# A change to a kernel

A Trainium2 kernel in raw Bass. Each change is traced through the code before it is run; then its result is given, and at the end why.

## The inputs

From the reference program:

~~~python
D_MODEL = 1024
BATCH = 1
SEQ = 256
DEPTH = 2
MLSTM_HEADS = 4
MLSTM_DQK = 64
MLSTM_DV = 128
MLSTM_CHUNK = 64
CONV_WIDTH = 4
MOBA_HEADS = 4
MOBA_DH = 64
MOBA_BLOCK = 256
MOBA_TOPK = 3
MOBA_Q_BLOCK = 64
ROPE_THETA = 500000.0
PARTIAL_ROPE_DIM = MOBA_DH // 4
MLA_HEADS = 4
MLA_NOPE = 64
MLA_ROPE = 32
MLA_DV = 64
MLA_Q_LORA = 384
MLA_KV_LORA = 256
MLA_ROPE_THETA = 10000.0
ATTN_Q_BLOCK = 128
D_FF = 4 * D_MODEL
NORM_EPS = 1e-6
MLSTM_WIDTH = MLSTM_HEADS * MLSTM_DV
MOBA_WIDTH = MOBA_HEADS * MOBA_DH
MLA_WIDTH = MLA_HEADS * MLA_DV
MIX_WIDTH = MLSTM_WIDTH + MOBA_WIDTH + MLA_WIDTH
MLA_QK_DIM = MLA_NOPE + MLA_ROPE
IN_SPLITS = (
    2 * MLSTM_HEADS * MLSTM_DQK,
    MLSTM_WIDTH,
    MLSTM_WIDTH,
    MLSTM_HEADS,
    MLSTM_HEADS,
    3 * MOBA_WIDTH,
    MLA_Q_LORA,
    MLA_KV_LORA,
    MLA_ROPE,
)
D_IN = sum(IN_SPLITS)
A_WIDTH = 512
A_CONV = 3
B_WIDTH = 512
B_CONV = 31
C_HEADS = 8
C_HEAD_DIM = 64
IDX_HEADS = 8
IDX_DIM = 32
TOPK_MAX = 256
TOP_E = 2
def setup_inputs(seed=0):
    out = dict(first_inputs(seed))
    for name, value in second_inputs(seed + 1).items():
        if name != "x":
            out[name + "_2"] = value
    return out
def setup_inputs(seed=0):
    import zlib
    import numpy as np
    out = dict(_drawn_inputs(seed))
    spreads = {}
    factors = {'conv_b': 8.0,
     'b_igate': 64.0,
     'g_mix_norm': 2.704,
     'g_mlstm_out': 6.334,
     'g_moba_q': 5.941,
     'g_moba_k': 5.526,
     'g_moba_out': 5.818,
     'g_cq': 5.977,
     'g_ckv': 4.89,
     'g_mla_q': 5.21,
     'g_mla_k': 7.344,
     'g_mla_out': 5.309,
     'g_mlp_norm': 2.908,
     'ab_conv_b_bias_2': 19.157,
     'ab_ln_g_2': 30.289,
     'ab_ln_b_2': 64.0,
     'diff_lam_2': 4.14,
     'diff_norm_g_2': 193.389,
     'moe_br_g_2': 63.632,
     'moe_br_e_2': 64.0,
     'rel_bias_2': 6.165,
     'norm_g_2': 3.954,
     'ada_b_2': 5.875,
     'moe_wr_g_2': 4.009,
     'moe_wr_e_2': 3.972,
     'moe_w_gate_2': 3.697,
     'moe_w_up_2': 3.445,
     'moe_w_down_2': 3.444}
    for name, (base, spread) in spreads.items():
        noise = np.random.default_rng([zlib.crc32(name.encode()), seed]).standard_normal(out[name].shape)
        drawn = base * np.exp(spread * noise) if base else spread * noise
        out[name] = jnp.asarray(drawn.astype(out[name].dtype))
    for name, factor in factors.items():
        out[name] = (out[name] * factor).astype(out[name].dtype)
    return out
~~~

## The kernel

This version passes the check below. Parts that the changes do not touch are left out, as marked.

~~~python
from contextlib import ExitStack
import numpy as np
import concourse.bass as bass
from concourse import mybir
F32 = mybir.dt.float32
I32 = mybir.dt.int32
ALU = mybir.AluOpType
ACT = mybir.ActivationFunctionType
AX_X = mybir.AxisListType.X
P = 128
S, TT = 256, 2
D, DT = 1024, 8
# ... lines 13 to 30 left out
JOB = {n: i for i, n in enumerate(JOBS)}
STATS = [("norm", [(0, 2, D)]), ("moba", [(0, 16, 64)]), ("lora", [(0, 2, 384), (2, 2, 256)]), ("mla", [(0, 16, 96)]),
         ("moba_out", [(0, 8, 64)]), ("mlstm_out", [(0, 8, 128)]), ("mla_out", [(0, 8, 64)]), ("post", [(0, 2, D)])]
STAT = {n: i for i, (n, _) in enumerate(STATS)}
# ... lines 35 to 42 left out
JOB2 = {n: i for i, n in enumerate(JOBS2)}
# ... lines 44 to 61 left out
class Counter:
    def __init__(self, eng, sem):
        self.eng, self.sem, self.base, self.n, self.waited = eng, sem, 0, 0, 0
# ... lines 65 to 67 left out
    def wait(self):
        if self.n > self.waited:
            self.eng.wait_ge(self.sem, self.base + self.n)
            self.waited = self.n
    def start(self, base):
        self.base, self.n, self.waited = base, 0, 0
# ... lines 74 to 82 left out
def first_and_second_block(nc, a, out, stop=None, dbg=None):
# ... lines 84 to 88 left out
    with ctx:
        bank = ctx.enter_context(nc.psum_tensor("bank", [P, 8, 512], F32))
        ring = sb("ring", [P, 6, UNIT])
        xres = sb("xres", [P, TT, D])
        xn = sb("xn", [P, TT, D])
# ... lines 94 to 99 left out
        earlier = sb("earlier", [P, P])
# ... lines 101 to 121 left out
        at = [0]
        def take(n, place=None):
            if place is None:
                place = at[0]
                at[0] += n
                assert at[0] <= WORK, at[0]
# ... lines 128 to 138 left out
        base_l = at[0]
# ... lines 140 to 142 left out
        base_a = at[0]
# ... lines 144 to 208 left out
        def unit_done(l, p):
            first, p = (0, p + UNITS1) if p < 0 else (1, p)
# ... lines 211 to 215 left out
            if kind == "up":
                return "up_filled", 16 * (l + first) + 2 * u + 2
            return ("down_half", 4 * (l + first)) if u == 7 else ("down_done", 7 * (l + first) + u + 1)
        bias = work[:, 0:6144].rearrange("p (h t n) -> p h t n", h=12, t=TT)
# ... lines 220 to 225 left out
        gm = work[:, 7776:7808].rearrange("p (i d) -> p i d", i=4)
# ... lines 227 to 229 left out
        def region(at, n, **kw):
            assert ph + at + n <= WORK
            return work[:, ph + at:ph + at + n]
# ... lines 233 to 239 left out
        mixT = xn[:, :, :].rearrange("p t d -> p (t d)").rearrange("p (c s) -> p c s", c=DT)
        dg_ab3 = xn[:, 1, :].rearrange("p (d n) -> p d n", d=DT)
        rowsA = region(0, 128)
        rowsB = region(128, 128)
        xeT = region(0, 2048).rearrange("p (d n) -> p d n", d=DT)
        pick = region(2048, 512).rearrange("p (t n) -> p t n", t=TT)
# ... lines 246 to 283 left out
        lnsq = misc[:, 300:301]
        qiT = region(2048, 2048).rearrange("p (h s) -> p h s", h=8)
        qkC = ring[:, 4, :].rearrange("p (h s) -> p h s", h=16)
        qkD = ring[:, 5, :].rearrange("p (h s) -> p h s", h=16)
        fin_g = hT[:, 0:4, :].rearrange("p k s -> p (k s)")
        out_sb = xn
        posr = gbc2[:, 256:512]
        posq = misc[:, 370:372]
        with_i = gbc2[:, 0:256]
        s2 = {n: sem(n + "_2") for n in (
            "rows_in", "rows_ps", "cols_done", "small_in", "cols_ready", "pos_ready", "job_filled", "job_drained", "xd_act", "xd_dve", "xn_scaled", "rbias_ready", "xT_filled", "xT_act", "xT_dve", "out_half", "stat_ready", "rstd_ready", "diag_ready", "gate_row_filled", "gate_row_drained",
            "u_ready", "uc_ready", "zb_ready", "zb_tanh", "y_ready", "uq_ready", "out_filled", "x_done",
            "rel_used", "scores", "masked", "exp_done", "pt_filled", "pt_drained", "x_half", "cd_ready", "od_filled", "lam_exp", "o_ready", "final_in", "moe_small_in")}
        landed2 = [sem(f"landed2_{i}") for i in range(6)]
        landed3 = [sem(f"landed3_{i}") for i in range(CD_RING)]
        sM = {n: sem(f"{n}_m") for n in (
            "logits_ps", "exp_in", "exp_out", "sel_ready", "rank_ps", "passes_ready", "zero_ready", "own_loop", "p_ready", "pickg_ready", "gathered",
            "xt_drained", "g_filled", "u_filled", "tanh_done", "g_free", "a_ready", "at_filled", "at_drained",
            "pg_filled", "pg_drained", "y_filled", "y_drained", "last_scatter")}
        landedM = [sem(f"landed_m{j}") for j in range(6)]
        moe_w = [a[n].rearrange("l e (p k) n -> l e p k n", k=DT) for n in ("moe_w_gate_2", "moe_w_up_2")] + [
            a["moe_w_down_2"].rearrange("l e (p k) n -> l e p k n", k=4)]
# ... lines 306 to 311 stand in the diff
        @block.sync
        def _(sp):
            sp.dma_start(xres[:, :, :], a["x"].rearrange("a (t p) d -> p (a t) d", p=P)).then_inc(s["x_in"], 16)
            sp.sem_inc(s["x_done"], 2)
            def layer_rows(l):
                for r, n, src in ((R_MIX, 8, a["g_mix_norm"].rearrange("l (r p) -> l r p", p=P)),
                                  (R_MLP, 8, a["g_mlp_norm"].rearrange("l (r p) -> l r p", p=P)),
                                  (R_CW, 16, a["conv_w"].rearrange("l w (r p) -> l (w r) p", p=P)),
                                  (R_CB, 4, a["conv_b"].rearrange("l (r p) -> l r p", p=P)),
                                  (R_GCQ, 3, a["g_cq"].rearrange("l (r p) -> l r p", p=P)),
                                  (R_GCKV, 2, a["g_ckv"].rearrange("l (r p) -> l r p", p=P)),
                                  (R_GOUT, 4, a["g_mlstm_out"]),
                                  (R_GOUT + 4, 2, a["g_moba_out"].rearrange("l (r a) d -> l r (a d)", a=2)),
                                  (R_GOUT + 6, 2, a["g_mla_out"].rearrange("l (r a) d -> l r (a d)", a=2))):
                    sp.dma_start(rowsC[r:r + n, :], src[l]).then_inc(s["layer_rows_in"], 16)
            def layer_small(l):
                with nc.allow_non_contiguous_dma("small vectors"):
                    for c, n, name in ((0, 64, "g_moba_q"), (64, 64, "g_moba_k"), (128, 96, "g_mla_q"), (224, 96, "g_mla_k")):
                        sp.dma_start(gbc[:, c:c + n], a[name].unsqueeze(1)[l].broadcast_to([P, n])).then_inc(s["layer_small_in"], 16)
                    for c, name in ((0, "b_igate"), (1, "b_fgate")):
                        sp.dma_start(bif[:, c:c + 1], a[name].unsqueeze(2)[l]).then_inc(s["layer_small_in"], 16)
                    if l == 0:
# ... lines 334 to 350 left out
            for l in range(L1):
# ... lines 352 to 356 left out
                for i, (kind, u) in enumerate(MLP_ORDER):
# ... lines 358 to 414 left out
            def moe_pairs(i, it0, first):
                m = sM
                with sp.Fori(first, PAIRS) as pr:
                    it = it0 + pr
                    for kind, (name, value) in enumerate((("g_filled", it + 1), ("u_filled", it + 1), ("y_filled", 2 * it + 2))):
                        sp.wait_ge(m[name], value)
                        stand(sp, s["passed"])
                        for e in range(2):
                            moe_load(i, 2 * pr + e, kind, 3 * e + kind)
# ... lines 424 to 426 left out
            def moe_stream(i, before):
                m = sM
                moe_pairs(i, before * PAIRS, 1)
                sp.wait_ge(m["passes_ready"], i + 1)
                n = sp.value_load(passes_i[i][0:1, 0:1], min_val=1, max_val=4)
                with sp.If(n > 1):
                    with sp.Fori(1, n) as q:
                        moe_pairs(i, (q + before) * PAIRS, 0)
# ... lines 435 to 474 left out
        def _(pool):
# ... lines 476 to 478 left out
            own.do(pool.affine_select(out=ident[:, :], in_=ident[:, :], compare_op=ALU.not_equal, fill=1.0, base=0,
# ... lines 480 to 490 left out
            for i, (_, parts) in enumerate(STATS):
# ... lines 492 to 500 left out
            own.do(pool.affine_select(out=qmask[:, P:S], in_=qmask[:, P:S], compare_op=ALU.is_ge, fill=NEG, base=0,
                                      pattern=[[-1, P]], channel_multiplier=1))
            for c in (0, 2):
                own.do(pool.affine_select(out=smask[:, c * P:c * P + P], in_=smask[:, c * P:c * P + P], compare_op=ALU.is_ge, fill=NEG,
                                          base=0, pattern=[[1, P]], channel_multiplier=-1))
            own.do(pool.affine_select(out=earlier[:, :], in_=earlier[:, :], compare_op=ALU.is_gt, fill=0.0, base=0,
                                      pattern=[[1, P]], channel_multiplier=-1))
            own.do(pool.affine_select(out=pickh[:, :, :], in_=pickh[:, :, :], compare_op=ALU.is_equal, fill=0.0, base=0,
                                      pattern=[[-1, HM], [0, P]], channel_multiplier=1))
            own.do(pool.iota(slot_no[:, :], pattern=[[1, SLOTS]], base=0, channel_multiplier=0, allow_small_or_imprecise_dtypes=True))
# ... lines 511 to 513 left out
            base = own.n
# ... lines 515 to 524 left out
            for l in range(L1):
                own.start(base + l * CHAIN)
# ... lines 527 to 533 left out
            own.start(base + L1 * CHAIN)
            pool.wait_ge(s["x_done"], 5)
            own.do(pool.iota(bno, pattern=[[1, BUCKETS]], base=0, channel_multiplier=0, allow_small_or_imprecise_dtypes=True))
# ... lines 537 to 546 left out
            for n, (cols, width) in enumerate(STATS2):
# ... lines 548 to 555 left out
        def _(pe):
# ... lines 557 to 570 left out
            def transposes(l, names, src, dst_cols):
                for i, nm in enumerate(names):
# ... lines 573 to 584 left out
            def scores(g, q, kf, plan, after=()):
                for i, heads in enumerate(plan):
# ... lines 587 to 594 left out
            def p_transposes(g0, plan):
                for i, heads in enumerate(plan):
# ... lines 597 to 600 left out
            def values(g0, plan, v, out_of):
                pe.wait_ge(s["pt_drained"], g0 + len(plan))
                for i, heads in enumerate(plan):
# ... lines 604 to 664 left out
            for l in range(L1):
# ... lines 666 to 758 left out
                transposes(l, ["mix0", "mix1", "mix2"], lambda c, t: xn[:, t, c * P:c * P + P], 6)
# ... lines 760 to 778 left out
                for c in (6, 7):
                    for t in range(TT):
                        last = pe.transpose(B(4)[:, (c % 2) * S + t * P:(c % 2) * S + t * P + P], xn[:, t, c * P:c * P + P], ident[:, :])
# ... lines 782 to 787 left out
                for i, (kind, u) in enumerate(MLP_ORDER):
# ... lines 789 to 811 left out
            def transposes2(names, src):
                for i, nm in enumerate(names):
# ... lines 814 to 823 left out
            def norm2(nth):
                for t in range(TT):
                    pe.wait_ge(s2["xd_act" if t == 0 else "xd_dve"], nth // 2 + 1)
                    turn(t, lambda c: xn[:, t, c * P:c * P + P])
# ... lines 828 to 830 left out
            def features(names, w, nth=None, first=0):
                for i, nm in enumerate(names, first):
# ... lines 833 to 839 left out
            def gate_row(names, n):
                pe.wait_ge(s2["diag_ready"], n)
                for i, nm in enumerate(names):
# ... lines 843 to 883 left out
            def moe(i, nth, before):
# ... lines 885 to 896 left out
                def clear(banks):
                    for b in banks:
                        pe.matmul(B(b), zeros, hT[:, 0:2, :].rearrange("p k s -> p (k s)"), start=True, stop=True, skip_group_check=True)
                pe.wait_ge(m["zero_ready"], i + 1)
                clear((3,))
                pe.wait_ge(m["exp_in"], 2 * i + 1)
                clear((0, 1, 2))
                pe.wait_ge(m["sel_ready"], i + 1)
                pe.matmul(B(5)[:, 0:NE], earlier[:, :], sel_e[:, 0, :], start=True, stop=True)
                pe.matmul(B(5)[:, NE:2 * NE], ones[:, :], sel_e[:, 0, :], start=True, stop=False)
                pe.matmul(B(5)[:, NE:2 * NE], earlier[:, :], sel_e[:, 1, :], start=False, stop=True).then_inc(m["rank_ps"], 1)
                pe.matmul(B(4)[:, 0:NE], ones[:, :], sel_e[:, 0, :], start=True, stop=False)
                pe.matmul(B(4)[:, 0:NE], ones[:, :], sel_e[:, 1, :], start=False, stop=True).then_inc(m["rank_ps"], 1)
                pe.wait_ge(s2["gate_row_drained"], i + 1)
                if i == 0:
                    pe.sem_inc(m["g_filled"], 1)
                    pe.sem_inc(m["pg_filled"], 1)
                    pe.sem_inc(m["u_filled"], 1)
                    pe.sem_inc(m["y_filled"], 2)
                pe.wait_ge(m["passes_ready"], i + 1)
                n = pe.value_load(passes_i[i][0:1, 0:1], min_val=1, max_val=4)
                X, T, G, U = B(4), B(5), B(6), B(7)
                wslot = [ring[:, j, :].rearrange("p (k n) -> p k n", k=4 if j % 3 == 2 else DT) for j in range(6)]
                def gather(piece, b):
                    for d in (2 * piece, 2 * piece + 1):
# ... lines 922 to 927 stand in the diff
                            drained(hf)
                        last = pe.matmul(B(2 * t + hf), pgT[:, t * P:t * P + P], ye[:, 512 * hf:512 * hf + 512], start=False, stop=True,
                                         skip_group_check=True)
                        if ends:
                            last.then_inc(m["last_scatter"], 1)
                def product(b, x, w, k, kk, c0):
                    for e in range(2):
# ... lines 935 to 941 stand in the diff
                        pe.wait_ge(m["y_drained"], 2 * pr + 1 + c)
# ... lines 943 to 950 stand in the diff
                    for t in range(TT):
                        last = pe.transpose(X[:, t * P:t * P + P], pickg[:, t, P * j:P * j + P], ident[:, :])
                    last.then_inc(m["pg_filled"], 1)
                def hidden_turned(pr):
                    pe.wait_ge(m["a_ready"], pr + 1)
                    for k in range(4):
                        last = pe.transpose(T[:, k * P:k * P + P], aa[:, k:k + 4 * P - 3:4], ident[:, :])
                    last.then_inc(m["at_filled"], 1)
                def down(pr, hf):
                    if hf == 0:
                        pe.wait_ge(m["at_drained"], pr + 1)
                        for c in (2, 5):
                            pe.wait_ge(landedM[c], 16 * pr + 16)
# ... lines 964 to 973 stand in the diff
                        scatter(1)
                        if j == 0:
# ... lines 976 to 989 stand in the diff
                    it0 = (q + before) * QUADS
# ... lines 991 to 1001 stand in the diff
                return n
            def gate_row_b45(i):
                pe.wait_ge(s2["diag_ready"], 2 * i + 2)
                for b in range(2):
                    for d in range(4):
                        last = pe.matmul(B(6 + b)[:, d * P:d * P + P], ones[:, :], dg_m[:, 4 * b + d, :], start=True, stop=True)
                last.then_inc(s2["gate_row_filled"], 1)
            n0 = moe(0, 1, 0)
            norm2(2)
            pe.wait_ge(s2["x_done"], 2)
            def cd_unit(j):
                pe.wait_ge(landed3[j % CD_RING], 16 * (j // CD_RING + 1))
                return wide2(j, COLS_OF_CD[j][1], DT, CD_RING)
            w = cd_unit(0)
            features(["qi"], w, 2)
            b = job2("ki")
            for k in range(DT):
                pe.matmul(b[0:32, 0:S], w[:, k, 256:288], hT[:, k, :], start=(k == 0), stop=(k == DT - 1))
            for t in range(TT):
                for k in range(DT):
                    last = pe.matmul(b[:, S + 8 * t:S + 8 * t + 8], hT[:, k, t * P:t * P + P], w[:, k, 288:296], start=(k == 0), stop=(k == DT - 1))
# ... lines 1023 to 1036 left out
            def projection(name, unit):
                if name[0] == "v":
                    natural2(name, cd_unit(unit))
                else:
                    features([name], cd_unit(unit), first=int(name[-1]))
            def scores2(g):
                q, kf = ((lambda h: qkC[0:64, 4 * g + h, :], lambda h: qkC[0:64, 8 + 4 * g + h, :]) if g < 2 else
                         (lambda h: qkD[0:64, 2 * h + g - 2, :], lambda h: qkD[0:64, 8 + 2 * h + g - 2, :]))
                for i, heads in enumerate(FULL):
                    if g > 0:
                        pe.wait_ge(s2["pt_drained"], 4 * (g - 1) + i + 1)
                    for c, (h, t, _) in enumerate(heads):
# ... lines 1049 to 1079 left out
            def mixed(q):
                b = job2("cm%d" % q)
                if q < 2:
                    pe.wait_ge(s2["cd_ready"], 2)
                    for c in range(2 * q, 2 * q + 2):
                        for t in range(TT):
                            last = pe.transpose(b[:, (c % 2) * S + t * P:(c % 2) * S + t * P + P], xn[:, t, c * P:c * P + P], ident[:, :])
                else:
                    t = q - 2
                    pe.wait_ge(s2["cd_ready"], 3 + t)
                    for c in range(4):
                        last = pe.transpose(b[:, c * P:c * P + P], xn[:, t, (4 + c) * P:(4 + c) * P + P], ident[:, :])
# ... lines 1092 to 1127 left out
        def _(act):
            own = Counter(act, s["act_own"])
            act.sem_inc(s["up_square"], 2)
            def drain(l, name, *copies):
                act.wait_ge(s["job_filled"], NJ * l + JOB[name] + 1)
                b = B(JOB[name] % 4)
                for i, (o, view, kw) in enumerate(copies):
# ... lines 1135 to 1137 left out
            def drain_cols(l, names, dst, col, n=DT):
                for i, nm in enumerate(names):
                    act.wait_ge(s["job_filled"], NJ * l + JOB[nm] + 1)
                    b = B(JOB[nm] % 4)
                    for c in range(2 * i, min(2 * i + 2, n)):
                        ins = act.activation(dst[:, c, :], b[:, (c % 2) * S:(c % 2) * S + S], ACT.Copy, scale=colsC[:, col + c:col + c + 1])
# ... lines 1144 to 1146 left out
            def exps(g0, plan):
                for i, heads in enumerate(plan):
                    act.wait_ge(s["masked"], g0 + i + 1)
                    col = 0
                    for j, (h, t, kts) in enumerate(heads):
                        n = P * len(kts)
                        ins = act.activation(sc[:, i, col:col + n], sc[:, i, col:col + n], ACT.Exp, bias=nmx[:, i, j:j + 1],
# ... lines 1154 to 1160 left out
            base = own.n
# ... lines 1162 to 1165 left out
            def raw_drains(use, col):
                for i in (0, 2):
                    act.wait_ge(s["xT_filled"], 4 * use + i + 1)
                    for c in (2 * i, 2 * i + 1):
                        ins = act.activation(hT[:, c, :], B(4 + i)[:, (c % 2) * S:(c % 2) * S + S], ACT.Copy, scale=colsC[:, col + c:col + c + 1])
                    ins.then_inc(s["xT_act"], 1)
            def first_columns():
# ... lines 1173 to 1176 left out
                act.activation(stat[:, 7, 0:DT], cond[:, :], ACT.Tanh, scale=0.5).then_inc(s["cond_act"], 1)
# ... lines 1178 to 1180 left out
            for l in range(L1):
                own.start(base + l * CHAIN)
# ... lines 1183 to 1192 left out
                def rest(u, n, t):
                    drain(l, "r%d%d" % (u, t), (qkv[:, t, 512 * u:512 * u + n], lambda b: b[:, 0:n], {"scale": r_col(t)}))
# ... lines 1195 to 1198 left out
                act.activation(cv2[:, :, :], cv[:, :, :], ACT.Tanh, scale=0.5).then_inc(s["conv_tanh"], 1)
# ... lines 1200 to 1202 left out
                act.activation(rows[2], rows[2], ACT.Ln, bias=1.0).then_inc(s["gate_log"], 1)
# ... lines 1204 to 1206 left out
                act.activation(rows[6], rows[6], ACT.Exp, scale=-1.0).then_inc(s["rows_exp"], 1)
# ... lines 1208 to 1214 left out
                for h in range(HM):
                    g = mls[:, h, :]
                    act.activation(g[:, 0:S], g[:, 0:S], ACT.Exp, bias=gcol[:, 0, h:h + 1])
                    ins = act.activation(g[:, S:3 * P], g[:, S:3 * P], ACT.Exp, bias=gcol[:, 1, h:h + 1])
# ... lines 1219 to 1221 left out
                for t in range(TT):
                    drain(l, "v%d" % t, (vext[:, t, :, 0:DV], lambda b: b[:, :].rearrange("p (h v) -> p h v", h=HM), {"scale": r_col(t)}))
# ... lines 1224 to 1231 left out
                for t in range(TT):
                    if t == 0:
                        act.wait_ge(s["diag_r"], l + 1)
                    drain(l, "o%d" % t, (og[:, t, :], lambda b: b[:, :], {"func": ACT.Tanh, "scale": half_r[:, t:t + 1]}))
# ... lines 1236 to 1241 left out
                for c in (6, 7):
                    ins = act.activation(hT[:, c, :], B(4)[:, (c % 2) * S:(c % 2) * S + S], ACT.Copy, scale=colsC[:, R_GOUT + c:R_GOUT + c + 1])
# ... lines 1244 to 1264 left out
            def norm_drains(nth):
                sh = modc[:, nth // 2, 24 * (nth % 2):24 * (nth % 2) + 8]
                for q in (0, 2):
                    act.wait_ge(s2["xT_filled"], 4 * nth + q + 1)
                    for c in (2 * q, 2 * q + 1):
                        ins = act.activation(hT[:, c, :], B(4 + q)[:, (c % 2) * S:(c % 2) * S + S], ACT.Identity, scale=gm[:, nth, c:c + 1], bias=sh[:, c:c + 1])
# ... lines 1271 to 1277 left out
            def scaled_first(nth):
                k = NORM_STAT[nth]
                act.wait_ge(s2["rstd_ready"], k + 1)
                act.activation(xn[:, 0, :], xres[:, 0, :], ACT.Copy, scale=rstd[:, k % len(STATS), 0:1]).then_inc(s2["xd_act"], 1)
            def scaled_for_gather(i):
                for t in range(TT):
                    k = NORM_STAT[2 * i + 1] + t
                    act.wait_ge(s2["rstd_ready"], k + 1)
                    ins = act.activation(xn[:, t, :].rearrange("p (d n) -> p d n", d=DT), xres[:, t, :].rearrange("p (n d) -> p d n", d=DT), ACT.Copy,
                                         scale=rstd[:, k % len(STATS), 0:1])
# ... lines 1288 to 1293 left out
            for j, u in enumerate(AB_ORDER):
                for i in range(2):
                    b = j2("ab%d" % (2 * j + i))
                    out2(act.activation(abx[u][:, 2 * i:2 * i + 2, :], two(b), ACT.Tanh if u == 4 else ACT.Copy, scale=0.5 if u >= 3 else 1.0))
# ... lines 1298 to 1307 left out
            out2(act.activation(var, B(OWN_BANK["ln_var"])[:, 0:S], ACT.Sqrt, scale=1.0 / 512, bias=lnsq))
            for c in range(4):
                act.wait_ge(s2["zb_ready"], c + 1)
                act.activation(abx[4][:, c, :], abx[3][:, c, :], ACT.Tanh, bias=half_cols[:, 4 + c:5 + c]).then_inc(s2["zb_tanh"], 1)
            def moe(i, before):
                m = sM
                raw_drains(i)
                for d in range(DT):
                    ins = act.activation(dg_m[:, d, :], ident[:, :], ACT.Copy, scale=modc[:, i, 40 + d:41 + d])
                ins.then_inc(s2["diag_ready"], 1)
                scaled_for_gather(i)
                act.wait_ge(s2["gate_row_filled"], i + 1)
                for b in range(2):
                    ins = act.activation(gbc2[:, 512 * b:512 * b + 512], B(6 + b), ACT.Copy)
                ins.then_inc(s2["gate_row_drained"], 1)
                act.wait_ge(m["exp_in"], 2 * i + 1)
                act.activation(fx[:, :, 0:4], fx[:, :, 0:4], ACT.Exp).then_inc(m["exp_out"], 1)
                act.wait_ge(m["exp_in"], 2 * i + 2)
                act.activation(rsm[:, 8:10], rsm[:, 8:10], ACT.Exp).then_inc(m["exp_out"], 1)
                if i == 0:
                    act.sem_inc(m["y_drained"], 2)
                    act.sem_inc(m["pg_drained"], 1)
                act.wait_ge(m["passes_ready"], i + 1)
# ... lines 1331 to 1342 stand in the diff
                    act.activation(th, G, ACT.Tanh, scale=0.5).then_inc(m["tanh_done"], 1)
                def gates_turned(pr):
                    act.wait_ge(m["pg_filled"], pr + 2)
                    act.activation(pgT, X[:, 0:2 * P], ACT.Copy).then_inc(m["pg_drained"], 1)
                def hidden_turned(pr):
                    act.wait_ge(m["at_filled"], pr + 1)
                    act.activation(aTe[:, :, :], T.rearrange("p (k n) -> p k n", k=4), ACT.Copy).then_inc(m["at_drained"], 1)
# ... lines 1350 to 1372 stand in the diff
                act.wait_ge(s2["x_half"], 2 * i + 2)
                act.activation(region(0, 1024), xres[:, 0, :], ACT.Square, accum_out=stat[:, k % len(STATS), 0:1]).then_inc(s2["stat_ready"], 1)
            n0 = moe(0, 0)
            first_squares(0)
            scaled_first(2)
            norm_drains(2)
            b = j2("qi")
            for r in range(4):
                ins = act.activation(qiT[0:32, r:r + 5:4, :], two(b)[32 * r:32 * r + 32], ACT.Copy)
            out2(ins)
            b = j2("ki")
            act.activation(kiT[0:32, :], b[0:32, 0:S], ACT.Copy)
            out2(act.activation(wix[:, :, :], b[:, S:S + 16].rearrange("p (t h) -> p t h", t=TT), ACT.Copy))
            def relevance(h):
                b = j2("rel%d" % h)
                if h >= 4:
                    act.wait_ge(s2["rel_used"], h - 3)
                out2(act.activation(sc4[:, h % 4, :], b, ACT.Relu))
            def projected(name):
                b = j2(name)
                i, half = "cd".index(name[1]), int(name[2])
                if name[0] == "v":
                    out2(act.activation(vcd[:, i, half, :], b, ACT.Copy))
                    return
                dst, first = (qkC, qkD)[i], 8 * "qk".index(name[0]) + 4 * half
                act.activation(dst[0:64, first:first + 3:2, :], two(b)[0:64], ACT.Copy)
                out2(act.activation(dst[0:64, first + 1:first + 4:2, :], two(b)[64:128], ACT.Copy))
            def exponents(g):
                for i, heads in enumerate(FULL):
                    act.wait_ge(s2["masked"], 4 * g + i + 1)
                    for c, (h, t, _) in enumerate(heads):
                        ins = act.activation(sc4[:, i, c * S:c * S + S], sc4[:, i, c * S:c * S + S], ACT.Exp, bias=nmx[:, i, c:c + 1],
# ... lines 1405 to 1410 left out
            def values_c(g):
                b = j2("oc%d" % g)
                out2(act.activation(xn[:, :, 256 * g:256 * g + 256], b.rearrange("p (t n) -> p t n", t=TT), ACT.Copy))
# ... lines 1414 to 1436 left out
            for t in range(TT):
                b = j2("od0%d" % t)
                out2(act.activation(xn[:, t, 512:1024], b, ACT.Copy))
# ... lines 1440 to 1444 left out
            for t in range(TT):
                name = "cm%d" % (2 + t)
                act.wait_ge(s2["job_filled"], JOB2[name] + 1)
                out2(act.activation(hT[:, 4:8, t * P:t * P + P], B(OWN_BANK[name]).rearrange("p (c n) -> p c n", c=4), ACT.Copy, scale=dcol))
# ... lines 1449 to 1451 left out
        def _(dve):
            own = Counter(dve, s["dve_own"])
            do, wait = own.do, own.wait
            def norm_rows(l, name, view, width, tiles):
                i = STAT[name]
                n = len(tiles)
                for k, (src, w) in enumerate(view):
# ... lines 1459 to 1471 left out
            def full_squares(l, name):
                col = stat[:, STAT[name], :]
                wait()
                for t in range(TT):
                    ins = dve.tensor_tensor_reduce(xn[:, t, :], xres[:, t, :], xres[:, t, :], 1.0, 0.0, ALU.mult, ALU.add, col[:, t:t + 1])
# ... lines 1477 to 1510 left out
            def logits(g0, plan, scale, mask):
                for i, heads in enumerate(plan):
# ... lines 1513 to 1517 left out
                    do(dve.scalar_tensor_tensor(dst, view, scale, mask(i, heads, n), ALU.mult, ALU.add))
# ... lines 1519 to 1543 left out
            base = own.n
# ... lines 1545 to 1554 left out
            def turned_drains(nth):
                sh = modc[:, nth // 2, 24 * (nth % 2):24 * (nth % 2) + 8]
                for q in (1, 3):
                    dve.wait_ge(s2["xT_filled"], 4 * nth + q + 1)
                    for c in (2 * q, 2 * q + 1):
                        ins = dve.tensor_scalar(hT[:, c, :], B(4 + q)[:, (c % 2) * S:(c % 2) * S + S], gm[:, nth, c:c + 1], sh[:, c:c + 1], ALU.mult, ALU.add)
# ... lines 1561 to 1573 left out
            def updated(n, filled, scratch, after, between=None, act_squares=False):
                r = []
                for t in range(TT):
                    done = s2["x_half" if t == 0 else "x_done"]
                    halves = [slice(0, 512), slice(512, 1024)] if t == 1 or act_squares else [slice(0, 1024)]
                    for hf, c in enumerate(halves):
# ... lines 1580 to 1586 left out
                    ins.then_inc(done, 1)
                    dve.wait_ge(done, n)
# ... lines 1589 to 1605 left out
            def scaled_second(r):
                dve.tensor_scalar(xn[:, 1, :], xres[:, 1, :], r[1](), None, ALU.mult).then_inc(s2["xd_dve"], 1)
            def second_columns():
                dve.wait_ge(s2["cols_done"], 1)
                for i in range(4):
                    g = colsA[:, A_NORM + 8 * i:A_NORM + 8 * i + 8] if i % 2 == 0 else norm_p[:, i // 2, :]
                    do(dve.scalar_tensor_tensor(gm[:, i, :], modc[:, i // 2, 24 * (i % 2) + 8:24 * (i % 2) + 16], 1.0, g, ALU.add, ALU.mult))
# ... lines 1613 to 1618 left out
            def first_tables():
# ... lines 1620 to 1627 left out
                T = [trig[:, i, :, :] for i in range(8)]
                do(dve.tensor_tensor(T[1], T[0], spread(posn[:, :], 2, 24), ALU.mult))
                wait()
                do(dve.tensor_scalar(T[2], T[1], 1.0 / (2 * np.pi), None, ALU.mult))
                wait()
                do(dve.tensor_scalar(T[3], T[2], ROUND, None, ALU.add))
                wait()
                do(dve.tensor_scalar(T[2], T[3], ROUND, None, ALU.subtract))
                wait()
                for c, (src, dst) in zip((TWO_PI_A, TWO_PI_B, TWO_PI_C), ((1, 3), (3, 4), (4, 3))):
                    do(dve.scalar_tensor_tensor(T[dst], T[2], -c, T[src], ALU.mult, ALU.add))
                    wait()
                do(dve.tensor_scalar(T[4], T[3], 3.1415925, -3.1415925, ALU.min, ALU.max))
                wait()
                do(dve.scalar_tensor_tensor(T[2], T[4], -1.0, T[4], ALU.mult, ALU.max))
                wait()
                dve.tensor_scalar(T[5], T[2], -1.0, float(np.pi / 2), ALU.mult, ALU.add).then_inc(s["trig_dve"], 1)
# ... lines 1645 to 1651 left out
            for l in range(L1):
                own.start(base + l * CHAIN)
# ... lines 1654 to 1728 left out
                for i, (c, w) in enumerate(((CQ, 384), (CKV, 256))):
# ... lines 1730 to 1738 left out
                for i, (c, w) in enumerate(((CQ, 384), (CKV, 256))):
# ... lines 1740 to 1746 left out
                mo = heads_of(xn, 512, 4, 64)
# ... lines 1748 to 1774 left out
                for t in range(TT):
                    ins = dve.tensor_tensor(xn[:, t, 0:512].rearrange("p (h v) -> p h v", h=HM), num[:, :, t, 0:DV], spread(drec[:, :, t], 2, DV), ALU.mult)
# ... lines 1777 to 1782 left out
                hm = heads_of(xn, 0, HM, DV)
# ... lines 1784 to 1788 left out
                dve.scalar_tensor_tensor(xn[:, :, 0:512], og[:, :, :], 1.0, xn[:, :, 0:512], ALU.add, ALU.mult).then_inc(s["heads_ready"], 1)
                logits(6 * l + 3, CAUSAL, 96 ** -0.5, causal)
                ml = heads_of(xn, 768, 4, 64)
# ... lines 1792 to 1849 left out
                for t in range(TT):
# ... lines 1851 to 1862 left out
                    if l == L1 - 1:
                        r[t] = squared(t, xn[:, t, :])
# ... lines 1865 to 1867 left out
            own.start(base + L1 * CHAIN)
# ... lines 1869 to 1887 left out
            for k, thr in enumerate(THRESHOLDS):
# ... lines 1889 to 1891 left out
            for h in range(12):
                do(dve.tensor_copy(bias[:, h, :, :], cmask[:, :, :]))
# ... lines 1894 to 1900 left out
            def conv(dst, src, taps, first, last, col, bias_col):
                for w in range(first, last):
# ... lines 1903 to 1920 left out
            conv_b = lambda first, last: conv(abx[3], pb, 31, first, last, lambda w, c: colsB[:, 4 * w + c:4 * w + c + 1],
# ... lines 1922 to 1955 left out
            def router(i):
                dve.wait_ge(s2["moe_small_in"], 64 * i + 64)
                sh, g = modc[:, i, 24:32], gm[:, 2 * i + 1, :]
                do(dve.tensor_tensor(rprod, wr[:, :, :], spread(sh, 2, 36), ALU.mult))
# ... lines 1960 to 1974 left out
            def moe(i, with_bias, before):
# ... lines 1976 to 2039 left out
                X, T, G, U = B(4), B(5), B(6), B(7)
                def picks(run, dst, first, gated):
                    for t in range(TT):
                        for e in range(4):
                            c = slice(SLOTS * e, SLOTS * e + SLOTS)
                            r1 = rk[:, t, bass.ds(first + e, 1)]
                            if gated:
                                run(dve.tensor_scalar(dst[:, t, c], slotp, r1, gg[:, t, bass.ds(first + e, 1)], ALU.is_equal, ALU.mult))
                            else:
                                run(dve.tensor_scalar(dst[:, t, c], slotp, r1, None, ALU.is_equal))
                for t in range(TT):
                    do(dve.tensor_tensor(pick[:, t, :].rearrange("p (e n) -> p e n", e=4), spread(slotp, 1, 4), spread(rk[:, t, 0:4], 2, SLOTS), ALU.is_equal))
                wait()
                dve.sem_inc(m["p_ready"], 1)
                n = dve.value_load(passes_i[i][0:1, 0:1], min_val=1, max_val=4)
                def bias_of(bk, h0, h1):
                    if with_bias:
                        if h0 == 0:
                            mo.wait()
                            mo.do(dve.tensor_scalar(mask_b, bkt, bcmp[:, bass.ds(bk, 1)], None, ALU.is_equal))
                            mo.wait()
                        for h in range(h0, h1):
                            mo.do(dve.scalar_tensor_tensor(fl(bias[:, h]), mask_b, rbt[:, bass.ds(12 * bk + h, 1)], fl(bias[:, h]), ALU.mult, ALU.add))
                def gated(pr):
                    dve.wait_ge(m["tanh_done"], pr + 1)
                    dve.scalar_tensor_tensor(zz, th, 1.0, G, ALU.add, ALU.mult).then_inc(m["g_free"], 1)
                def upped(pr):
                    mo.wait()
# ... lines 2068 to 2074 stand in the diff
                    mo.wait()
                    dve.sem_inc(m["pickg_ready"], 1)
                    bias_of(4 * qd, 0, 6)
                    gated(2 * it)
# ... lines 2079 to 2085 stand in the diff
                    bias_of(4 * qd + 1, 0, 12)
                    gated(2 * it + 1)
                    bias_of(4 * qd + 2, 0, 6)
                    upped(2 * it + 1)
                    bias_of(4 * qd + 2, 6, 12)
                    bias_of(4 * qd + 3, 0, 12)
                    mo.wait()
                    dve.sem_inc(m["own_loop"], MCHAIN - mo.n)
# ... lines 2094 to 2106 stand in the diff
                dve.wait_ge(s2["gate_row_drained"], i + 1)
                updated(2 * i + 2, lambda t, hf: dve.wait_ge(m["last_scatter"], 4 * i + 2 * t + hf + 1), scratch,
                        scaled_second if i == 0 else finished, None, True)
                return n
            def finished(r):
                dve.wait_ge(s2["final_in"], 16)
                for t in range(TT):
                    dve.scalar_tensor_tensor(out_sb[:, t, :], xres[:, t, :], r[t](), fin_g, ALU.mult, ALU.mult).then_inc(s2["o_ready"], 1)
            n0 = moe(0, True, 0)
            turned_drains(2)
            for h in range(8):
                drained("rel%d" % h)
                for t in range(TT):
                    src, w = sc4[:, h % 4, S * t:S * t + S], wix[:, t, h:h + 1]
                    if h == 0:
                        ins = dve.tensor_scalar(isc[:, t, :], src, w, None, ALU.mult)
                    else:
                        ins = dve.scalar_tensor_tensor(isc[:, t, :], src, w, isc[:, t, :], ALU.mult, ALU.add)
                    if t == 0:
                        do(ins)
                wait()
# ... lines 2128 to 2143 left out
            def softmax(g):
                for i, heads in enumerate(FULL):
# ... lines 2146 to 2151 left out
                    do(dve.scalar_tensor_tensor(dst, B(4 + i).rearrange("p (h n) -> p h n", h=2), 64 ** -0.5, bias[:, hb:hb + 2, t, :], ALU.mult, ALU.add))
# ... lines 2153 to 2161 left out
            def divided(g):
                drained("oc%d" % g if g < 2 else "od01")
                v, width = (heads_of(xn, 256 * g, 4, 64), 64) if g < 2 else (heads_of(xn, 512, 4, 128), 128)
# ... lines 2165 to 2183 left out
            def normed(t):
                v = xn[:, t, 512:1024].rearrange("p (h d) -> p h d", h=4)
                dve.tensor_tensor(v, v, spread(r[t](), 2, 128), ALU.mult).then_inc(s2["cd_ready"], 1)
            for t in range(TT):
                dve.wait_ge(s2["od_filled"], t + 1)
                for h in range(4):
                    o = xn[:, t, 512 + 128 * h:640 + 128 * h]
# ... lines 2191 to 2196 left out
                for h in range(4):
                    o = xn[:, t, 512 + 128 * h:640 + 128 * h]
# ... lines 2199 to 2230 left out
~~~

## The check

Each version is built for the chip and then run in the instruction-level simulator with its race detector on. The run must end, and the outputs must be finite and agree with the reference within bounds. A version can fail by a data race, a semaphore race, a deadlock, NaN or inf, wrong values, a read of memory that it has not written, or a refusal by the build. The simulator fills memory that was never written with NaN and refuses most reads of bytes that still belong to an earlier tile.

## Change 1, to the kernel above

~~~diff
--- before.py
+++ after.py
@@ -306,6 +306,7 @@
         MCHAIN = 80
         PAIRS = NE // 2
         QUADS = NE // 4
+        XT_PASS = 4 * QUADS + 4
         def wide2(j, n, k=DT, slots=6):
             return ring[:, j % slots, 0:k * n].rearrange("p (k n) -> p k n", k=k)
         block = ctx.enter_context(nc.Block())
@@ -922,6 +923,15 @@
                         for t in range(TT):
                             last = pe.matmul(b[:, (d % 2) * S:(d % 2) * S + S], xn[:, t, d * P:d * P + P], pick[:, t, :], start=(t == 0), stop=(t == TT - 1))
                     last.then_inc(m["gathered"], 1)
+                def gather_pair(j, xt, banks):
+                    for piece, b in enumerate(banks):
+                        if piece >= 2 and j == 1:
+                            pe.wait_ge(m["xt_drained"], xt + piece - 1)
+                        for d in (2 * piece, 2 * piece + 1):
+                            for t in range(TT):
+                                last = pe.matmul(b[:, (d % 2) * P:(d % 2) * P + P], xn[:, t, d * P:d * P + P], pick[:, t, P * j:P * j + P],
+                                                 start=(t == 0), stop=(t == TT - 1))
+                        last.then_inc(m["gathered"], 1)
                 def scatter(t, ends=False, drained=None):
                     for hf in range(2):
                         if drained is not None:
@@ -935,7 +945,7 @@
                         h = slice(SLOTS * e, SLOTS * e + SLOTS)
                         last = pe.matmul(b[h, :], x[:, k, h], w[e][:, k, c0:c0 + 512], start=(k == 0), stop=(k == kk - 1))
                     return last
-                def hidden(it, j):
+                def hidden(it, j, xt):
                     pr = 2 * it + j
                     x = xeT[:, :, P * j:P * j + P]
                     for b, c, name in ((G, 0, "g_filled"), (U, 1, "u_filled")):
@@ -943,8 +953,8 @@
                         pe.wait_ge(landedM[c], 16 * pr + 16)
                         pe.wait_ge(landedM[c + 3], 16 * pr + 16)
                         for k in range(DT):
-                            if c == 0 and j == 0 and k % 2 == 0:
-                                pe.wait_ge(m["xt_drained"], 4 * it + 1 + k // 2)
+                            if c == 0 and k % 2 == 0:
+                                pe.wait_ge(m["xt_drained"], xt + 1 + k // 2)
                             last = product(b, x, (wslot[c], wslot[c + 3]), k, DT, 0)
                         last.then_inc(m[name], 1)
                 def gates_turned(it, j):
@@ -964,10 +974,10 @@
                     for k in range(4):
                         last = product((G, U)[hf], aTe, (wslot[2], wslot[5]), k, 4, 512 * hf)
                     last.then_inc(m["y_filled"], 1)
-                def quad(it, more):
+                def quad(it, xt, more, first=False):
                     for j in range(2):
                         pr = 2 * it + j
-                        hidden(it, j)
+                        hidden(it, j, xt + 4 if first and j == 1 else xt)
                         pe.wait_ge(m["pg_drained"], pr + 1)
                         scatter(0)
                         hidden_turned(pr)
@@ -976,14 +986,18 @@
                             pe.wait_ge(m["pickg_ready"], it + 1)
                         gates_turned(it, j)
                         down(pr, 0)
+                        if first and j == 0:
+                            pe.wait_ge(m["pg_drained"], pr + 2)
+                            gather_pair(1, xt + 4, (X, T, X, T))
                         if more and j == 1:
+                            done = xt + (8 if first else 4)
                             pe.wait_ge(m["p_ready"], it + 2 + i)
                             pe.wait_ge(m["pg_drained"], pr + 2)
                             gather(0, X)
                             gather(1, T)
-                            pe.wait_ge(m["xt_drained"], 4 * it + 5)
+                            pe.wait_ge(m["xt_drained"], done + 1)
                             gather(2, X)
-                            pe.wait_ge(m["xt_drained"], 4 * it + 6)
+                            pe.wait_ge(m["xt_drained"], done + 2)
                             gather(3, T)
                         down(pr, 1)
                 with pe.Fori(0, n) as q:
@@ -991,11 +1005,12 @@
                     pe.wait_ge(m["p_ready"], it0 + 1 + i)
                     pe.wait_ge(s2["xn_scaled"], i + 1)
                     pe.wait_ge(m["y_drained"], 2 * PAIRS * (q + before) + 2)
-                    for piece, b in enumerate((G, U, X, T)):
-                        gather(piece, b)
-                    with pe.Fori(0, QUADS - 1) as qd:
-                        quad((q + before) * QUADS + qd, True)
-                    quad((q + before) * QUADS + QUADS - 1, False)
+                    xt0 = (q + before) * XT_PASS
+                    gather_pair(0, xt0, (G, U, X, T))
+                    quad(it0, xt0, True, True)
+                    with pe.Fori(1, QUADS - 1) as qd:
+                        quad((q + before) * QUADS + qd, (q + before) * XT_PASS + 4 + 4 * qd, True)
+                    quad((q + before) * QUADS + QUADS - 1, xt0 + 4 * QUADS, False)
                 pe.wait_ge(m["pg_drained"], PAIRS * (n + before) + 1)
                 scatter(0, True, lambda hf: pe.wait_ge(m["y_drained"], 2 * PAIRS * (n + before) + 1 + hf))
                 scatter(1, True)
@@ -1331,12 +1346,15 @@
                 n = act.value_load(passes_i[i][0:1, 0:1], min_val=1, max_val=4)
                 sh = modc[:, i, 24:32]
                 X, T, G, U = B(4), B(5), B(6), B(7)
-                def gathered(it, piece, b):
-                    act.wait_ge(m["gathered"], 4 * it + piece + 1)
+                def gathered(xt, piece, b, x, n):
+                    act.wait_ge(m["gathered"], xt + piece + 1)
                     for d in (2 * piece, 2 * piece + 1):
-                        ins = act.activation(xeT[:, d, :], b[:, (d % 2) * S:(d % 2) * S + S], ACT.Identity, scale=gm[:, 2 * i + 1, d:d + 1],
-                                             bias=sh[:, d:d + 1])
+                        at = (d % 2) * n
+                        ins = act.activation(x[:, d, :], b[:, at:at + n], ACT.Identity, scale=gm[:, 2 * i + 1, d:d + 1], bias=sh[:, d:d + 1])
                     ins.then_inc(m["xt_drained"], 1)
+                def gathered_pair(xt, j, banks):
+                    for piece, b in enumerate(banks):
+                        gathered(xt, piece, b, xeT[:, :, P * j:P * j + P], P)
                 def gate(pr):
                     act.wait_ge(m["g_filled"], pr + 2)
                     act.wait_ge(m["g_free"], pr + 1)
@@ -1350,23 +1368,26 @@
                 def down(pr, hf):
                     act.wait_ge(m["y_filled"], 2 * pr + hf + 3)
                     act.activation(ye[:, 512 * hf:512 * hf + 512], (G, U)[hf], ACT.Copy).then_inc(m["y_drained"], 1)
-                def quad(it, more):
+                def quad(it, xt, more, first=False):
                     for j in range(2):
                         pr = 2 * it + j
                         gate(pr)
                         hidden_turned(pr)
                         gates_turned(pr)
                         down(pr, 0)
+                        if first and j == 0:
+                            gathered_pair(xt + 4, 1, (X, T, X, T))
                         if more and j == 1:
                             for piece, b in enumerate((X, T, X, T)):
-                                gathered(it + 1, piece, b)
+                                gathered(xt + (8 if first else 4), piece, b, xeT, S)
                         down(pr, 1)
                 with act.Fori(0, n) as q:
-                    for piece, b in enumerate((G, U, X, T)):
-                        gathered((q + before) * QUADS, piece, b)
-                    with act.Fori(0, QUADS - 1) as qd:
-                        quad((q + before) * QUADS + qd, True)
-                    quad((q + before) * QUADS + QUADS - 1, False)
+                    xt0 = (q + before) * XT_PASS
+                    gathered_pair(xt0, 0, (G, U, X, T))
+                    quad((q + before) * QUADS, xt0, True, True)
+                    with act.Fori(1, QUADS - 1) as qd:
+                        quad((q + before) * QUADS + qd, (q + before) * XT_PASS + 4 + 4 * qd, True)
+                    quad((q + before) * QUADS + QUADS - 1, xt0 + 4 * QUADS, False)
                 return n
             def first_squares(i):
                 k = NORM_STAT[2 * i + 2]
@@ -2068,7 +2089,7 @@
                     dve.wait_ge(m["g_free"], pr + 2)
                     dve.wait_ge(m["u_filled"], pr + 2)
                     dve.scalar_tensor_tensor(aa, zz, 0.5, U, ALU.mult, ALU.mult).then_inc(m["a_ready"], 1)
-                def quad(it, qd, base, more):
+                def quad(it, qd, base, xt, more):
                     mo.start(base)
                     dve.wait_ge(m["pg_filled"], 2 * it + 1)
                     picks(mo.do, pickg, 4 * qd, True)
@@ -2079,7 +2100,7 @@
                     bias_of(4 * qd, 6, 12)
                     upped(2 * it)
                     if more:
-                        dve.wait_ge(m["gathered"], 4 * it + 4)
+                        dve.wait_ge(m["gathered"], xt + 8)
                         picks(mo.do, pick, 4 * qd + 4, False)
                         mo.wait()
                         dve.sem_inc(m["p_ready"], 1)
@@ -2094,13 +2115,13 @@
                 PASS = QUADS * MCHAIN + 10
                 with dve.Fori(0, n) as q:
                     with dve.Fori(0, QUADS - 1) as qd:
-                        quad((q + before) * QUADS + qd, qd, (q + before) * PASS + qd * MCHAIN, True)
-                    quad((q + before) * QUADS + QUADS - 1, QUADS - 1, (q + before) * PASS + (QUADS - 1) * MCHAIN, False)
+                        quad((q + before) * QUADS + qd, qd, (q + before) * PASS + qd * MCHAIN, (q + before) * XT_PASS + 4 * qd, True)
+                    quad((q + before) * QUADS + QUADS - 1, QUADS - 1, (q + before) * PASS + (QUADS - 1) * MCHAIN, None, False)
                     mo.start((q + before) * PASS + QUADS * MCHAIN)
                     mo.do(dve.tensor_scalar(slotp, slotp, float(SLOTS), None, ALU.add))
                     mo.do(dve.tensor_scalar(bcmp, bcmp, 1000.0, None, ALU.add))
                     mo.wait()
-                    dve.wait_ge(m["gathered"], 4 * QUADS * (q + before) + 4 * QUADS)
+                    dve.wait_ge(m["gathered"], XT_PASS * (q + before) + XT_PASS)
                     picks(mo.do, pick, 0, False)
                     mo.wait()
                     dve.sem_inc(m["p_ready"], 1)
~~~

### Trace

1. The hunks in order.
 - Constants: `XT_PASS = 4 * QUADS + 4`.
 - PE adds `gather_pair(j, xt, banks)`. It reads `xn` and 128 columns of `pick`, writes 256 columns of a bank, and increments `gathered`.
 - PE `hidden` takes `xt` and waits on `xt_drained` for both j.
 - PE `quad` takes `xt` and `first`. With `first`, a second gather into X, T, X, T goes between `down(pr, 0)` and `down(pr, 1)` of j = 0. The next-quad gather waits use `done`.
 - PE pass loop: `gather_pair(0)`, a peeled first quad, `Fori(1, QUADS - 1)`, last quad.
 - ACT: `gathered` takes a destination and width, `gathered_pair` is added, `quad` and the pass loop are peeled the same way.
 - DVE: the `gathered` thresholds become `xt + 8` and `XT_PASS * (q + before) + XT_PASS`.

2. Total per pass. The first quad has 4 + 4 gather pieces. Each of the other QUADS - 1 quads has 4, gathered at the end of the quad before. The sum is 8 + 4(QUADS - 1) = 4·QUADS + 4 = XT_PASS. `spread(sh, 2, 36)` and `fx[:, :, 0:4]` suggest NE = 32, so QUADS = 8 and XT_PASS = 36. The algebra holds for any QUADS of at least 2. `Fori(1, 7)` runs 6 quads, plus two peeled ones, 8 in all. ACT emits the same number of `xt_drained` increments: 4, 4, then 4 for each of seven quads.

3. Thresholds, pass 0. Do the offsets land on the right pieces?
 - Quad 0, j = 0: `hidden(it, 0, 0)` waits for 1, 2, 3, 4, the drains of `gathered_pair(xt0, 0)`.
 - Quad 0, j = 1: the argument is `xt + 4`, so it waits for 5 to 8, the drains of the second half.
 - Gathers for quad 1 are pieces 9 to 12. ACT waits `gathered` at 8 + piece + 1. PE waits `done + 1` = 9 before reusing X and `done + 2` = 10 before reusing T. Those are pieces 0 and 1.
 - Quad 1: xt = 4 + 4 = 8, and hidden waits for 9 to 12. Its next gather has done = 12, ACT waits for 13 to 16.
 - Quad 6: xt = 28, hidden waits for 29 to 32, next pieces are 33 to 36.
 - Quad 7: xt = 32, hidden waits for 33 to 36. No further gather.
 - Pass 1: xt0 = 36, first piece 37. The counts join.
 - For j = 1 in quads 1 to 7 the waits repeat values already met, so they only pass through.

4. Bank G and U at a pass start. `gather_pair(0, ...)` writes G and U after `y_drained` at `2 * PAIRS * (q + before) + 2`. With the initial 2, that is every earlier down product copied out. From a layer's second pass on, X was last read by ACT `gates_turned`, and T by `hidden_turned`. ACT issues both ahead of `down(pr, 1)`, whose increment is counted in that wait, and the Trainium skill describes ScalarE's queue as strict FIFO. PE also waited `at_drained` directly. In `hidden`, the first product into G follows `xt_drained` at xt0 + 1, the drain of piece 0. The U product follows all four. Both closed.

5. Banks X and T at the new gather, pr = 0 of pass 0. X holds the transposes of `gates_turned`, copied by `act.activation(pgT, X[:, 0:2 * P], ...)`. `pg_drained` starts at 1, so this copy makes it 2, and `pe.wait_ge(m["pg_drained"], pr + 2)` asks exactly 2. T holds the hidden transposes, copied into `aTe`. `down(pr, 0)` has waited `at_drained` at pr + 1. Pieces 2 and 3 then reuse X and T: `xt + piece - 1` with xt = 4 gives 5 and 6, the drains of pieces 0 and 1.

6. After it: pieces 2 and 3 may still be undrained when `down(pr, 1)` starts, but that writes U, whose reader `upped` signalled `a_ready` before. The next writers of T and X are `hidden_turned(pr + 1)` and `gates_turned` for j = 1. Both follow `hidden` with its wait for 8. No two engines meet in one bank.

7. Could the j = 1 gather read an overwritten `pick`? DVE rewrites all four expert columns for the next quad. It waits `gathered` at xt + 8 with xt = XT_PASS·(q + before) + 4·qd. Quad 0: 8, so both halves are read. Quad 1: 12, so the quad-1 gather is done. Quad 6: 32, which is the gather for quad 7. The pass end waits for 36·(q + before) + 36, after all pieces. Leaving the old `4 * it + 4` would have raced here; the new expression does not. The last quad passes None with `more` False, so None is never added to.

8. `xeT` hazards. `gathered_pair(xt + 4, 1)` writes columns 128 to 255 of each d, while hidden for j = 0 reads 0 to 127. The j = 0 hidden product is also earlier in PE order than the `gathered` increment. The next full-width `gathered` write follows gathers issued after hidden for j = 1. At a pass start, the previous readers are earlier PE matmuls, and the Trainium skill says of TensorE that MATMULs start and complete in program order. Before first use of columns 128 to 255 in hidden j = 1, PE waits each d pair: k = 0 at 5, k = 2 at 6, k = 4 at 7, k = 6 at 8. Pieces are (0,1), (2,3), (4,5), (6,7), so they match.

9. Does a cycle arise? PE in the first quad: down(0), wait `pg_drained`, gather four, down(1). ACT: gate, hidden_turned, gates_turned, down(0), drain four, down(1). ACT down(0) needs `y_filled` 2·pr + 3, which PE's down(0) increments before the gather. PE's wait for 5 needs ACT's first drain, which needs `gathered` 5, already issued. DVE at `gathered` 8 has already done gated(0) and upped(0), everything PE needs to reach the gather. PE's hidden for j = 1 needs no DVE result beyond those. The next-quad gather waits `p_ready`, which DVE gives after count 8. DVE then runs `gated(1)`, which ACT feeds. No cycle.

10. Accumulation in PSUM. `gather_pair` opens a group per d with `start=(t == 0)` and closes it at t = 1 before the next d opens. The next `start` clears bits of the bank but not data, as the Trainium skill's PSUM page says, and the finished d is not added to again. The output is 128 fp32 columns at 0 or 128, within one bank. ACT reads `b[:, at:at + n]` with n = P, the same offsets, and for whole quads n = S matches `gather`'s S offset.

11. Values. Half j takes `pick[:, t, P * j:P * j + P]`, whose expert slots are `SLOTS * e` pairs, the same columns hidden reads from `xeT`. Scale and bias per d are unchanged. `xn` must live through the second gather; later gathers in the same pass already read it, and the printed next writers `scaled_first`, `scaled_second` and `finished` stand after `last_scatter`.

12. Names and legality. `at`, `x` and `n` are local to `gathered`. `it0` is set in the PE loop. `xt0` is an expression of `q` and `before`, neither of which the inner loop rewrites. Multiplying by a constant that is no power of two already occurs with PASS on DVE. Whether PE and ACT take 36 the same way, and register pressure, are not shown. Unprinted lines might also wait on `gathered` or `xt_drained`; the printed waits are all converted.

13. Weighing: no fault found. The riskiest new access is the mid-quad gather into X and T. It is closed by `pe.wait_ge(m["pg_drained"], pr + 2)` for X, by `at_drained` in `down(pr, 0)` for T, and by DVE's `xt + 8` for `pick`. The forecast is a pass, with leftover doubt on the unprinted lines and expression handling.

Verdict before the run: it passes the check (chance of passing: 89 in 100).

### Result

The version passed the check.

## Why change 1 passed

A near version failed with a data race:

~~~text
PsumBankConflict: PSUM bank conflict (core 0): Activation READ(bank) and the earlier PE WRITE(bank) both use PSUM bank 4, partitions 0-31, and nothing orders them: the earlier instruction is PE instruction #1734 and engine Activation is only synchronized with PE instructions through #1730.
Prior Instruction I-2923 :  PE Matmult out=[dt.float32@bank_set+2432:[[4096, 128], [1, 128]]] in=[dt.float32@work_set+11520:[[17024, 128], [1, 128]], dt.float32@xn_set+1408:[[2048, 128], [1, 128]]] start_tensor_calc=False stop_tensor_calc=True tile_size=(128, 128) tile_position=(0, 0)  update:S[gathered_m]++1
[cut]
~~~

From that version to this one:

~~~diff
--- before.py
+++ after.py
@@ -924,11 +924,13 @@
                             last = pe.matmul(b[:, (d % 2) * S:(d % 2) * S + S], xn[:, t, d * P:d * P + P], pick[:, t, :], start=(t == 0), stop=(t == TT - 1))
                     last.then_inc(m["gathered"], 1)
-                def gather_pair(j):
-                    for d in range(DT):
-                        for t in range(TT):
-                            last = pe.matmul((X, T)[d // 4][:, (d % 4) * P:(d % 4) * P + P], xn[:, t, d * P:d * P + P], pick[:, t, P * j:P * j + P],
-                                             start=(t == 0), stop=(t == TT - 1))
-                        if d % 2:
-                            last.then_inc(m["gathered"], 1)
+                def gather_pair(j, xt, banks):
+                    for piece, b in enumerate(banks):
+                        if piece >= 2 and j == 1:
+                            pe.wait_ge(m["xt_drained"], xt + piece - 1)
+                        for d in (2 * piece, 2 * piece + 1):
+                            for t in range(TT):
+                                last = pe.matmul(b[:, (d % 2) * P:(d % 2) * P + P], xn[:, t, d * P:d * P + P], pick[:, t, P * j:P * j + P],
+                                                 start=(t == 0), stop=(t == TT - 1))
+                        last.then_inc(m["gathered"], 1)
                 def scatter(t, ends=False, drained=None):
                     for hf in range(2):
@@ -987,5 +989,5 @@
                         if first and j == 0:
                             pe.wait_ge(m["pg_drained"], pr + 2)
-                            gather_pair(1)
+                            gather_pair(1, xt + 4, (X, T, X, T))
                         if more and j == 1:
                             done = xt + (8 if first else 4)
@@ -1004,6 +1006,6 @@
                     pe.wait_ge(s2["xn_scaled"], i + 1)
                     pe.wait_ge(m["y_drained"], 2 * PAIRS * (q + before) + 2)
-                    gather_pair(0)
                     xt0 = (q + before) * XT_PASS
+                    gather_pair(0, xt0, (G, U, X, T))
                     quad(it0, xt0, True, True)
                     with pe.Fori(1, QUADS - 1) as qd:
@@ -1348,10 +1350,10 @@
                     act.wait_ge(m["gathered"], xt + piece + 1)
                     for d in (2 * piece, 2 * piece + 1):
-                        at = (d % (2 * S // n)) * n
+                        at = (d % 2) * n
                         ins = act.activation(x[:, d, :], b[:, at:at + n], ACT.Identity, scale=gm[:, 2 * i + 1, d:d + 1], bias=sh[:, d:d + 1])
                     ins.then_inc(m["xt_drained"], 1)
-                def gathered_pair(xt, j):
-                    for piece in range(4):
-                        gathered(xt, piece, (X, T)[piece // 2], xeT[:, :, P * j:P * j + P], P)
+                def gathered_pair(xt, j, banks):
+                    for piece, b in enumerate(banks):
+                        gathered(xt, piece, b, xeT[:, :, P * j:P * j + P], P)
                 def gate(pr):
                     act.wait_ge(m["g_filled"], pr + 2)
@@ -1375,5 +1377,5 @@
                         down(pr, 0)
                         if first and j == 0:
-                            gathered_pair(xt + 4, 1)
+                            gathered_pair(xt + 4, 1, (X, T, X, T))
                         if more and j == 1:
                             for piece, b in enumerate((X, T, X, T)):
@@ -1382,5 +1384,5 @@
                 with act.Fori(0, n) as q:
                     xt0 = (q + before) * XT_PASS
-                    gathered_pair(xt0, 0)
+                    gathered_pair(xt0, 0, (G, U, X, T))
                     quad((q + before) * QUADS, xt0, True, True)
                     with act.Fori(1, QUADS - 1) as qd:
~~~

The easiest place to break was the bank in which each half-width piece lands. ACT starts draining as soon as a piece increments `gathered`, while PE is already issuing the next piece.

The near version put d = 0 to 3 into X and 4 to 7 into T through `(X, T)[d // 4]`, incrementing after every odd d. ACT, released by d = 1, could read X while PE wrote d = 2 and 3 there. The message matches. Offset 2432 is bank 4 (2048) plus 384, the d = 3 block, and xn offset 1408 is t = 1, d = 3. PE #1734 is four matmuls after #1730, the last one ACT was synchronized with. Which call collided is not named; likely `gather_pair(0)`, the first issued.

In this version `for piece, b in enumerate(banks)` changes bank with every piece. The first half uses G, U, X, T once each. The second reuses X and T only after `pe.wait_ge(m["xt_drained"], xt + piece - 1)`, values 5 and 6 in pass 0, the drains of its pieces 0 and 1.

The deciding rule is in the message and the PSUM skill page: two engines may not use one bank and quadrant unordered, even at different columns.

On a chip. No chip run of this version is shown, and a pass in the simulator leaves that open.

The trace in hindsight. The forecast was right. Step 5 decided it for the second half: the waits 5 and 6 before X and T are reused. For the first half no step says outright that consecutive pieces use four different banks; steps 1 and 4 only imply it.

Step 7 is false in "Quad 6: 32, which is the gather for quad 7". Pieces 29 to 32 are quad 6's own gather, and quad 7's are 33 to 36, as step 3 has it. The threshold 32 is still right, because DVE rewrites `pick` for quad 7 only after quad 6's gather has read it.

The result settles for the simulator the doubts of step 12, about the factor 36 on PE and ACT, registers and unprinted waits. Step 2's NE = 32 was an inference from shapes.

To carry over. When a PSUM gather is split into smaller pieces that another engine drains one by one, check that each piece goes to a bank that no undrained piece uses or waits for that piece's drain; disjoint columns of one bank do not protect it.
